# A change to a kernel

A Trainium2 kernel in Tile. Each change is traced through the code before it is run; then its result is given, and at the end why.

## The inputs

From the reference program:

~~~python
D_MODEL = 2048
BATCH = 1
SEQ = 256
DEPTH = 1
HEAD_DIM = 128
N_HEADS_TOTAL = D_MODEL // HEAD_DIM
N_DIFF_HEADS = N_HEADS_TOTAL // 2
N_MOBA_HEADS = N_HEADS_TOTAL - N_DIFF_HEADS
DIFF_SUB = HEAD_DIM // 2
DIFF_W = N_DIFF_HEADS * HEAD_DIM
MOBA_W = N_MOBA_HEADS * HEAD_DIM
MIX_W = DIFF_W + MOBA_W
IN_COLS = 3 * DIFF_W + 3 * MOBA_W
ROPE_THETA = 500000.0
ROT_FRACTION = 4
MOBA_BLOCK = 256
MOBA_TOPK = 3
MOBA_Q_CHUNK = 32
DIFF_Q_CHUNK = 128
FFN_DIM = 5632
CONV_W = 3
LN_EPS = 1e-5
RMS_EPS = 1e-5
DEEPNORM_ALPHA = (2.0 * DEPTH) ** 0.25
DEEPNORM_BETA = (8.0 * DEPTH) ** -0.25
DIFF_SCALE = DIFF_SUB ** -0.5
MOBA_SCALE = HEAD_DIM ** -0.5
kernel_name = "hymba_diffattn_moba_convffn_deepnorm"
_drawn_inputs = setup_inputs
def setup_inputs(seed: int = 0) -> dict:
    key = jax.random.key(seed)
    ks = jax.random.split(key, 16)
    f32 = jnp.float32
    x = jax.random.normal(ks[0], (BATCH, SEQ, D_MODEL), f32)
    w_in = jax.random.normal(ks[1], (DEPTH, D_MODEL, IN_COLS), f32) * D_MODEL ** -0.5
    col_scale = np.ones((IN_COLS,), np.float32)
    col_scale[2 * DIFF_W:3 * DIFF_W] = DEEPNORM_BETA
    col_scale[3 * DIFF_W + 2 * MOBA_W:] = DEEPNORM_BETA
    w_in = w_in * jnp.asarray(col_scale)
    lambda_q1 = jax.random.normal(ks[2], (DEPTH, DIFF_SUB), f32) * 0.1
    lambda_k1 = jax.random.normal(ks[3], (DEPTH, DIFF_SUB), f32) * 0.1
    lambda_q2 = jax.random.normal(ks[4], (DEPTH, DIFF_SUB), f32) * 0.1
    lambda_k2 = jax.random.normal(ks[5], (DEPTH, DIFF_SUB), f32) * 0.1
    subln_g = 1.0 + 0.02 * jax.random.normal(ks[6], (DEPTH, HEAD_DIM), f32)
    w_out = jax.random.normal(ks[7], (DEPTH, MIX_W, D_MODEL), f32) * (MIX_W ** -0.5 * DEEPNORM_BETA)
    ln1_g = 1.0 + 0.02 * jax.random.normal(ks[8], (DEPTH, D_MODEL), f32)
    ln1_b = 0.02 * jax.random.normal(ks[9], (DEPTH, D_MODEL), f32)
    w_up = jax.random.normal(ks[10], (DEPTH, D_MODEL, 2 * FFN_DIM), f32) * (D_MODEL ** -0.5 * DEEPNORM_BETA)
    conv_w = jax.random.normal(ks[11], (DEPTH, CONV_W, FFN_DIM), f32) * CONV_W ** -0.5
    conv_b = 0.02 * jax.random.normal(ks[12], (DEPTH, FFN_DIM), f32)
    w_down = jax.random.normal(ks[13], (DEPTH, FFN_DIM, D_MODEL), f32) * (FFN_DIM ** -0.5 * DEEPNORM_BETA)
    ln2_g = 1.0 + 0.02 * jax.random.normal(ks[14], (DEPTH, D_MODEL), f32)
    ln2_b = 0.02 * jax.random.normal(ks[15], (DEPTH, D_MODEL), f32)
    return {"x": x, "w_in": w_in, "lambda_q1": lambda_q1, "lambda_k1": lambda_k1,
            "lambda_q2": lambda_q2, "lambda_k2": lambda_k2, "subln_g": subln_g,
            "w_out": w_out, "ln1_g": ln1_g, "ln1_b": ln1_b, "w_up": w_up,
            "conv_w": conv_w, "conv_b": conv_b, "w_down": w_down,
            "ln2_g": ln2_g, "ln2_b": ln2_b}
def setup_inputs(seed=0):
    import zlib
    import numpy as np
    out = dict(_drawn_inputs(seed))
    spreads = {}
    factors = {'lambda_k2': 6.342,
     'subln_g': 22.26,
     'ln1_g': 7.716,
     'ln1_b': 7.487,
     'conv_b': 8.0,
     'ln2_g': 7.737,
     'ln2_b': 7.666}
    for name, (base, spread) in spreads.items():
        noise = np.random.default_rng([zlib.crc32(name.encode()), seed]).standard_normal(out[name].shape)
        drawn = base * np.exp(spread * noise) if base else spread * noise
        out[name] = __import__('jax').numpy.asarray(drawn.astype(out[name].dtype))
    for name, factor in factors.items():
        out[name] = (out[name] * factor).astype(out[name].dtype)
    return out
~~~

## The kernel

This version passes the check below. Parts that the changes do not touch are left out, as marked.

~~~python
import math
from contextlib import ExitStack
import numpy as np
import concourse.bass as bass
import concourse.tile as tile
from concourse import mybir
from concourse.masks import make_identity
from concourse._compat import with_exitstack
F32 = mybir.dt.float32
F32R = mybir.dt.float32r
AF = mybir.ActivationFunctionType
ALU = mybir.AluOpType
P = 128
D = 2048
S = 256
HD = 128
NH = 16
NDIFF = 8
# ... lines 19 to 21 left out
FT = FFN // P
# ... lines 23 to 25 left out
ALPHA = 2.0 ** 0.25
DIFF_SCALE = SUB ** -0.5
MOBA_SCALE = HD ** -0.5
LAM_INIT = 0.8 - 0.6 * math.exp(0.0)
MASKED = -3.0e38
C_G1, C_B1, C_W, C_CB, C_SG = 0, KT, 2 * KT, 2 * KT + 3 * FT, 2 * KT + 4 * FT
N_COLS = C_SG + 1
PAIRED = 2
WARM = 10
PAIRED_END = 4
PT = FT // 2
# ... lines 37 to 44 stand in the diff
    nc = tc.nc
    PE, DVE, ACT, POOL, SP = nc.tensor, nc.vector, nc.scalar, nc.gpsimd, nc.sync
    def pool(name, bufs=1, space=None):
        kw = {} if space is None else {"space": space}
        return ctx.enter_context(tc.tile_pool(name=name, bufs=bufs, **kw))
    keep = pool("keep")
    splits = pool("splits", 6)
    work = pool("work", 2)
    psum = pool("psum", 1, bass.MemoryType.PSUM)
    dram = pool("dram", 1, bass.MemoryType.DRAM)
    ctx.enter_context(tc.manual_schedule())
    bank = [psum.tile([P, 512], F32, name=f"bank{i}") for i in range(8)]
    loaded, parts, waiting = {}, {}, {}
    stream = []
    for n in range(2):
        for p in range(VP):
            stream.append(("v", p, n, None))
    for h in range(NH):
        stream.append(("q", h, 0, a["w_qk"][h, 0]))
        stream.append(("k", h, 0, a["w_qk"][h, 1]))
    for half in range(2):
        for j in range(8):
            stream.append(("o", half, j, a["w_o"][half, j]))
    for f in range(FT):
        stream.append(("g", f, 0, a["w_u"][f, 0]))
        stream.append(("u", f, 0, a["w_u"][f, 1]))
    for p in range(PT - 2, PT):
        stream.append(("d", p, 0, p))
    for j, p in enumerate((*range(PT - LATE, PT), PT - LATE - 1, *range(EARLY, PT - LATE - 1))):
        stream.append(("d", p, 1, j))
    NS = len(stream)
    first_q = 2 * VP
    first_o = next(i for i, s in enumerate(stream) if s[0] == "o")
    first_u = next(i for i, s in enumerate(stream) if s[0] == "g")
    first_d = next(i for i, s in enumerate(stream) if s[0] == "d")
    def pieces(i, half=None):
        cuts = [0, 2048] if half is None and stream[i][0] != "v" else [0, 1024, 2048]
        both = [(x, y) for x, y in zip(cuts, cuts[1:])]
        return [p for p in both if half is None or p[0] // 1024 == half]
# ... lines 84 to 86 left out
    def raw_tile(last=False):
        n = turn.pop(0)
        if not last:
            turn.append(n)
        return keep.tile([P, 2048], F32, name="raw", tag=f"raw{n}"), n
    def load_down(t, p, n):
        b = t.rearrange("p (b c) -> p b c", c=512)
        src = [a["w_d"][2 * p + k][:, n * 1024:(n + 1) * 1024].rearrange("p (b c) -> p b c", c=512) for k in range(2)]
        SP.dma_start(b[:, 0:4:3], src[0])
        SP.dma_start(b[:, 1:3], src[1])
    def load(i):
# ... lines 98 to 110 left out
        for x, y in pieces(i):
            if stream[i][0] == "v":
                _, p, n, _ = stream[i]
# ... lines 114 to 119 left out
    def by_dma(i, half):
        kind, h, _, _ = stream[i]
        return kind == "k" and h < NDIFF and half == 1
    def split(i, half, both=None):
# ... lines 124 to 126 left out
        if both is None:
            o = MOVE_AT if stream[i][0] in "vod" or i - first_u in (0, 1) else 0
            hi, lo = (splits.tile([P, 1088], F32R, name=n)[:, o:o + 1024] for n in ("hi", "lo"))
        else:
            hi, lo = both[:, half], both[:, 2 + half]
        for x, y in pieces(i, half):
# ... lines 133 to 135 left out
            if by_dma(i, half):
                ACT.activation(lo[:, s], t[:, x:y], AF.Copy, scale=-1.0)
                POOL.dma_start(lo[:, s], t[:, x:y], accum_op=ALU.add)
            ACT.activation(hi[:, s], t[:, x:y], AF.Copy)
            if not by_dma(i, half):
                DVE.tensor_tensor(lo[:, s], t[:, x:y], hi[:, s].bitcast(F32), ALU.subtract)
        parts[i, half] = (hi, lo)
    def split_hi(i, half):
# ... lines 144 to 146 left out
        hi, lo = (splits.tile([P, 1088], F32R, name=n)[:, o:o + 1024] for n in ("hi", "lo"))
        t = loaded[i] if half == 0 else loaded.pop(i)
        ACT.activation(hi, t[:, half * 1024:half * 1024 + 1024], AF.Copy)
        parts[i, half] = (hi, lo)
        waiting[i, half] = t
    def split_lo(i, half):
        if (i, half) in waiting:
            hi, lo = parts[i, half]
            t = waiting.pop((i, half))
            DVE.tensor_tensor(lo, t[:, half * 1024:half * 1024 + 1024], hi.bitcast(F32), ALU.subtract)
    def split_first(i):
        t = loaded.pop(i)
        for c in range(2):
            parts[i, c] = tuple(splits.tile([P, 1088], F32R, name=n)[:, MOVE_AT:MOVE_AT + 1024] for n in ("hi", "lo"))
        for k in range(2):
            split_x(2 * i + k, 2 * i + k + 1)
            for c in range(2):
                hi, lo = (x[:, k * 512:k * 512 + 512] for x in parts[i, c])
                src = t[:, c * 1024 + k * 512:c * 1024 + k * 512 + 512]
                ACT.activation(hi, src, AF.Copy)
                DVE.tensor_tensor(lo, src, hi.bitcast(F32), ALU.subtract)
    def weights(i, x, w):
        hi, lo = parts[i, x // 1024]
        return hi[:, x % 1024:x % 1024 + w], lo[:, x % 1024:x % 1024 + w]
    x2 = keep.tile([P, KT, 2, S], F32R, name="x2", tag="t2")
    xh, xl = x2[:, :, 0], x2[:, :, 1]
    z = keep.tile([P, 2, D], F32, name="z")
    xraw = z.rearrange("p t d -> p (t d)")
    def load_x(k0, k1):
        SP.dma_start(xraw[:, k0 * S:k1 * S], a["xT"][:, k0:k1].rearrange("p k t -> p (k t)"))
    def split_x(k0, k1):
        t = xraw[:, k0 * S:k1 * S].rearrange("p (k t) -> p k t", t=S)
        ACT.activation(xh[:, k0:k1], t, AF.Copy)
        DVE.tensor_tensor(xl[:, k0:k1], t, xh[:, k0:k1].bitcast(F32), ALU.subtract)
    cst = {}
    FOUR = {"cos_d": 0, "sin_d": 1, "mask": 2}
    def load_table(n):
        t = cst["four"][:, FOUR[n]] if n in FOUR else keep.tile([P, S], F32, name=n)
        SP.dma_start(t, a[n])
        cst[n] = t
    def load_consts():
        cst["four"] = keep.tile([P, 4, S], F32, name="four")
        for n in ("cos_d", "sin_d", "mask"):
            load_table(n)
        lam4 = cst["four"][:, 3].rearrange("p (a b) -> p a b", b=SUB)
        vec = keep.tile([P, N_COLS], F32, name="vec")
        SP.dma_start(vec, a["vecs"])
        cst["vec"] = vec
        src = a["lams"]
        SP.dma_start(lam4, bass.AP(tensor=src.tensor, offset=src.offset, ap=[[0, P], [SUB, 4], [1, SUB]]))
        ident = keep.tile([P, P], F32, name="ident")
        make_identity(nc, ident)
        cst["ident"] = ident
        half = keep.tile([P, 2], F32, name="half")
        POOL.memset(half, -0.5)
        cst["half"] = half
        cst["lam4"] = lam4
    def lambdas():
        vec, lam4 = cst["vec"], cst["lam4"]
        pr = keep.tile([P, 2, SUB], F32, name="pr", tag="sin_m")
        DVE.tensor_tensor(pr[:, 0], lam4[:, 0], lam4[:, 1], ALU.mult)
        DVE.tensor_tensor(pr[:, 1], lam4[:, 2], lam4[:, 3], ALU.mult)
        ls = keep.tile([P, 4], F32, name="ls")
        DVE.reduce_sum(ls[:, 0:2], pr, axis=mybir.AxisListType.X)
        ACT.activation(ls[:, 2:4], ls[:, 0:2], AF.Exp)
        nlam = keep.tile([P, 2], F32, name="nlam")
        DVE.tensor_tensor(nlam[:, 0:1], ls[:, 3:4], ls[:, 2:3], ALU.subtract)
        DVE.tensor_scalar(nlam[:, 1:2], nlam[:, 0:1], -LAM_INIT, None, op0=ALU.add)
        cst["nlam"] = nlam[:, 1:2]
        sg = keep.tile([P, 1], F32, name="sg")
        DVE.tensor_scalar(sg, vec[:, C_SG:C_SG + 1], 1.0 - LAM_INIT, None, op0=ALU.mult)
        cst["sg"] = sg
    def mm(out, lhsT, rhs, start, stop):
        PE.matmul(out, lhsT, rhs, start=start, stop=stop)
    def mm_feature(dst, i, t2):
        for k in range(KT):
            if k == KT // 2:
                middle(i)
            wh, wl = weights(i, k * P, P)
            mm(dst, wh, t2[:, k].rearrange("p j t -> p (j t)"), k == 0, False)
            mm(dst[:, 0:S], wl, t2[:, k, 0], False, k == KT - 1)
    def added(dst, src):
        ACT.activation(dst, src[:, S:2 * S], AF.Copy)
        DVE.tensor_tensor(dst, src[:, 0:S], dst, ALU.add)
    def mm_token(dst, i, x, ah, al, first, last):
        w = [weights(i, x + c * 512, 512) for c in range(len(dst))]
        for c, d in enumerate(dst):
            mm(d, ah, w[c][0], first, False)
        for c, d in enumerate(dst):
            mm(d, ah, w[c][1], False, False)
        for c, d in enumerate(dst):
            mm(d, al, w[c][0], False, last)
    heads = {}
    def head(j, h):
        if j not in heads:
            heads[j] = keep.tile([P, NH, S], F32R, name=("mh", "ml")[j], tag=("ma", "mb")[j])
        return heads[j][:, h]
    vals = keep.tile([P, 4, 2, 512], F32, name="val", tag="big")
    att = {}
    after = {}
    LATER = 9
    def at(step, fn, *args, rank=LATER):
        after.setdefault(step, []).append((rank, len(after.get(step, ())), fn, args))
    e_tile, e_count = {}, [0, 0]
    def e_place(j, dtype=F32):
        if dtype not in e_tile:
            e_tile[dtype] = keep.tile([P, 6, 3 * P], dtype, name="e", tag="e")
        n = e_count[j] % 3
        e_count[j] += 1
# ... lines 256 to 262 stand in the diff
        if j == 0:
            att[h] = work.tile([P, 2, S], F32, name="m1")
        added(att[h][:, j], qk_bank(h, j))
    def rope(h):
        qk = att[h]
        if h < NDIFF:
            c, s = cst["cos_d"], cst["sin_d"]
            mask = [(j + 8) % 16 if j < 16 else j for j in range(32)]
        else:
            c, s = cst["cos_m"], cst["sin_m"]
            mask = [(j + 16) % 32 for j in range(32)]
        c, s = (t.unsqueeze(1).broadcast_to([P, 2, S]) for t in (c, s))
        sh = work.tile([P, 2, S], F32, name="sh", bufs=1)
        DVE.stream_shuffle(sh.rearrange("p j t -> p (j t)"), qk.rearrange("p j t -> p (j t)"), mask)
        DVE.tensor_tensor(qk, qk, c, ALU.mult)
        DVE.tensor_tensor(sh, sh, s, ALU.mult)
        DVE.tensor_tensor(qk, qk, sh, ALU.add)
    def products(h):
        qk = att.pop(h)
        n = 2 if h < NDIFF else 1
# ... lines 283 to 290 left out
    def scores(h):
        n = 2 if h < NDIFF else 1
        scale = DIFF_SCALE if h < NDIFF else MOBA_SCALE
        mx = work.tile([P, 4], F32, name="mx")
        nm = work.tile([P, 4], F32, name="nm")
        es = []
        for j in range(n):
            e = e_place(j)
            sb = score_banks(h)[j]
            for t, (o, w) in enumerate(((0, P), (P, 2 * P))):
                DVE.tensor_tensor_reduce(
                    e[:, o:o + w], sb[:, o:o + w], cst["mask"][:, 2 * P - w:], scale=1.0, scalar=MASKED,
                    op0=ALU.add, op1=ALU.max, accum_out=mx[:, 2 * j + t:2 * j + t + 1])
            es.append(e)
        DVE.tensor_scalar(nm[:, :2 * n], mx[:, :2 * n], -scale, None, op0=ALU.mult)
        att[h] = es, nm, scale
    def exps(h):
        es, nm, scale = att[h]
        n = len(es)
        sm = work.tile([P, 4], F32, name="sm")
# ... lines 311 to 316 left out
    def probs(h):
        es, sm = att[h]
        n = len(es)
        rs = work.tile([P, 4], F32, name="rs")
        DVE.reciprocal(rs[:, :2 * n], sm[:, :2 * n])
        if n == 2:
            DVE.tensor_scalar(rs[:, 2:4], rs[:, 2:4], cst["nlam"], None, op0=ALU.mult)
        p = es[0]
        for t, (o, w) in enumerate(((0, P), (P, 2 * P))):
            if n == 2:
                DVE.tensor_scalar(es[1][:, o:o + w], es[1][:, o:o + w], rs[:, 2 + t:3 + t], None, op0=ALU.mult)
                DVE.scalar_tensor_tensor(p[:, o:o + w], p[:, o:o + w], rs[:, t:t + 1], es[1][:, o:o + w],
                                         op0=ALU.mult, op1=ALU.add)
            else:
                DVE.tensor_scalar(p[:, o:o + w], p[:, o:o + w], rs[:, t:t + 1], None, op0=ALU.mult)
        att[h] = p
# ... lines 333 to 342 stand in the diff
        src = OB[:, S:2 * S]
        hi, lo = head(0, h), head(1, h)
        if scale is None:
            ACT.activation(hi, src, AF.Copy)
            DVE.tensor_tensor(lo, src, hi.bitcast(F32), ALU.subtract)
        else:
            ACT.activation(hi, src, AF.Copy, scale=scale)
            DVE.scalar_tensor_tensor(lo, src, scale, hi.bitcast(F32), op0=ALU.mult, op1=ALU.subtract)
    def out_diff(h):
        pt, v = att[h], vals[:, h // 4]
        c = slice((h % 4) * HD, (h % 4 + 1) * HD)
        mm(OB[:, 0:P], pt[:, 0:P], v[:, 0, c], True, True)
        mm(OB[:, P:2 * P], pt[:, P:2 * P], v[:, 0, c], True, False)
        mm(OB[:, P:2 * P], pt[:, 2 * P:3 * P], v[:, 1, c], False, True)
    def out_norm(h):
        on = work.tile([P, S], F32, name="on")
        ss = work.tile([P, 2], F32, name="ss")
        rr = work.tile([P, 2], F32, name="rr")
        for t in range(2):
            o = slice(t * P, (t + 1) * P)
            ACT.activation(on[:, o], OB[:, o], AF.Square, accum_out=ss[:, t:t + 1])
        DVE.tensor_scalar(ss, ss, 1.0 / HD, RMS_EPS, op0=ALU.mult, op1=ALU.add)
        POOL.tensor_tensor(rr, ss, cst["half"], ALU.pow)
        att[h] = on, rr
    def out_scaled(h):
        on, rr = att[h]
        for t in range(2):
            o = slice(t * P, (t + 1) * P)
            ACT.activation(on[:, o], OB[:, o], AF.Copy, scale=rr[:, t:t + 1])
        att[h] = on
    def out_diff_t(h):
        on = att.pop(h)
        for t in range(2):
            PE.transpose(OB[:, S + t * P:S + (t + 1) * P], on[:, t * P:(t + 1) * P], cst["ident"])
    def out_moba(h):
        pt, v = att.pop(h), vals[:, h // 4]
        c = slice((h % 4) * HD, (h % 4 + 1) * HD)
        mm(OB[:, S:2 * S], v[:, 0, c], pt[:, 0:S], True, False)
        mm(OB[:, S + P:2 * S], v[:, 1, c], pt[:, S:S + P], False, True)
    gb = {}
    stats = {}
    def load_gb(which, both):
        for j, n in enumerate(("g", "b")):
            t = both[:, j]
            src = a[f"ln{which}_{n}"]
            SP.dma_start(t, bass.AP(tensor=src.tensor, offset=src.offset, ap=[[0, P], [1, D]]))
            gb[n] = t
    def z_piece(t, c, src, ln, w=512, alpha=ALPHA):
        s = slice(c * w, (c + 1) * w)
        DVE.scalar_tensor_tensor(z[:, t, s], z[:, t, s], alpha, src, op0=ALU.mult, op1=ALU.add)
        if (ln, t) not in stats:
            stats[ln, t] = work.tile([P, D // w, 6], F32, name=f"st{w}")
        DVE.bn_stats(stats[ln, t][:, c], z[:, t, s])
    def ln_stats(t, ln):
        mv = work.tile([P, 2], F32, name="mv")
        ve = work.tile([P, 1], F32, name="ve")
        rstd = work.tile([P, 1], F32, name="rstd")
        DVE.bn_aggr(mv, stats[ln, t].rearrange("p c s -> p (c s)"))
        DVE.tensor_scalar(ve, mv[:, 1:2], LN_EPS, None, op0=ALU.add)
        POOL.tensor_tensor(rstd, ve, cst["half"][:, 0:1], ALU.pow)
        return mv, rstd
    kept = {}
    def act_ring():
        if "ring" not in kept:
            t = kept["ring"] = keep.tile([P, 4096], F32, name="ring", tag="mb")
            kept["raw"], kept["gb"] = t[:, 1536:3584], t[:, 3584:]
            kept["parts"], kept["sums"] = (dram.tile([PT - LATE, P, 4, S], F32R, name=n) for n in ("dparts", "dsums"))
        return kept["ring"][:, 0:1536].rearrange("p (n k t) -> p n k t", k=2, t=S)
    def act_pair(p):
        return act_ring()[:, p % 3]
    def act_spill(p):
        SP.dma_start(kept["parts"][p].bitcast(F32), side["x"].bitcast(F32))
        if p < EARLY or p in sevens:
            SP.dma_start(kept["sums"][p].bitcast(F32), side["sp"].bitcast(F32))
    def act_back(i):
        if i >= NS or stream[i][2] == 0 or stream[i][1] >= PT - LATE:
            return
        _, p, _, j = stream[i]
        if "back" not in kept:
            kept["back"] = keep.tile([P, 4, 4, S], F32R, name="back", tag="big")
        t = down_slot()[:, 14:].rearrange("p a (b t) -> p (a b) t", t=S) if i == NS - 1 else kept["back"][:, j % 4]
        POOL.dma_start(t, kept["parts"][p])
        for h in range(2):
            aparts[i, h] = t[:, 2 * h], t[:, 2 * h + 1]
        if seven(i):
            if "sback" not in kept:
                kept["sback"] = keep.tile([P, 2, 4, S], F32R, name="sback", tag="mb")
            t = kept["sback"][:, j % 2]
            POOL.dma_start(t, kept["sums"][p])
            sums[i] = [(t[:, 2 * h, k * P:(k + 1) * P], t[:, 2 * h + 1, k * P:(k + 1) * P]) for h in range(2)
                       for k in range(2)]
    def down_slot():
        if "slot" not in kept:
            kept["slot"] = keep.tile([P, 16, 512], F32R, name="slot", tag="t2")
        return kept["slot"]
    gates = {}
    def gate_in(f, g):
        vec = cst["vec"]
        gates[f] = work.tile([P, S], F32, name="gc", tag="on")
        ACT.activation(gates[f], g, AF.Identity, bias=vec[:, C_CB + f:C_CB + f + 1],
                       scale=vec[:, C_W + 2 * FT + f:C_W + 2 * FT + f + 1])
    def gate_taps(f, g):
        gc = gates[f]
        w = [cst["vec"][:, C_W + j * FT + f:C_W + j * FT + f + 1] for j in range(2)]
        DVE.scalar_tensor_tensor(gc[:, 1:], g[:, 0:S - 1], w[1], gc[:, 1:], op0=ALU.mult, op1=ALU.add)
        DVE.scalar_tensor_tensor(gc[:, 2:], g[:, 0:S - 2], w[0], gc[:, 2:], op0=ALU.mult, op1=ALU.add)
    def gate_out(f):
        ACT.activation(gates[f], gates[f], AF.Silu)
    def act_out(f, u):
        DVE.tensor_tensor(act_pair(f // 2)[:, f % 2], u, gates.pop(f), ALU.mult)
    aparts, sums = {}, {}
# ... lines 454 to 459 stand in the diff
        if "ends" not in kept:
            kept["ends"] = keep.tile([P, 6, 3 * P], F32R, name="ends", tag="e")
        n = 2 * (p - PT + LATE) + k
        hi, lo = (work.tile([P, S], F32R, name=g, tag="pt") if (p, k) == (PT - 1, 1) else
                  kept["ends"][:, 3 * j + n, 0:S] for j, g in enumerate(("ah", "al")))
        src = act_pair(p)[:, k]
        ACT.activation(hi, src, AF.Copy)
        DVE.tensor_tensor(lo, src, hi.bitcast(F32), ALU.subtract)
        for j, (kind, q, _, _) in enumerate(stream):
            if kind == "d" and q == p:
                aparts[j, k] = (hi, lo)
    gap = []
    def act_sums(i):
# ... lines 473 to 479 stand in the diff
        DVE.tensor_tensor(f[0][:, 0], a21, a11, ALU.subtract)
        DVE.tensor_tensor(f[0][:, 1], a22, a21, ALU.subtract)
        DVE.tensor_tensor(f[1][:, 0], f[0][:, 1], a11, ALU.add)
        DVE.tensor_tensor(f[1][:, 1], a12, f[1][:, 0], ALU.subtract)
        sums[i] = f
    def act_sums_split(i):
        if stream[i][0] == "d":
            return
        f = sums[i]
        out = []
        for j in range(2):
            if j == 1 and not gap:
                gap.append(work.tile([P, 8], F32, name="gap", bufs=1))
            if j == 0:
                hi, lo = (e_place(k, F32R)[:, 0:S] for k in range(2))
            else:
                hi, lo = (work.tile([P, S], F32R, name=n, tag=g) for n, g in (("wh", "pt"), ("wl", "on")))
            hi, lo = (x.rearrange("p (k t) -> p k t", t=P) for x in (hi, lo))
            ACT.activation(hi, f[j], AF.Copy)
            DVE.tensor_tensor(lo, f[j], hi.bitcast(F32), ALU.subtract)
            out += [(hi[:, k], lo[:, k]) for k in range(2)]
        sums[i] = out
    blocks = {}
    def blocks_raw(i):
        kind, p, n, _ = stream[i]
        t = loaded[i].rearrange("p (b c) -> p b c", c=512)
# ... lines 506 to 525 stand in the diff
        for j in js:
            DVE.tensor_tensor(lo[:, 3 + j], f[j % 2 if j < 2 else 0], hi[:, 3 + j].bitcast(F32), ALU.subtract)
    def blocks_whole(i):
        if stream[i][0] == "d":
            hi, lo, _ = blocks[i]
            t = raws_of.pop(i).rearrange("p (b c) -> p b c", c=512)
            ACT.activation(hi[:, 0:3], t[:, 0:3], AF.Copy)
            DVE.tensor_tensor(lo[:, 0:3], t[:, 0:3], hi[:, 0:3].bitcast(F32), ALU.subtract)
    raws_of = {}
    def blocks_sum(i, j):
        t = loaded[i].rearrange("p (b c) -> p b c", c=512)
        f = blocks[i][2]
        _, b21, b22, _ = ORDER[stream[i][0]]
        DVE.tensor_tensor(f[0], t[:, b21 if j else b22], f[0], ALU.subtract)
        if j == 1:
            raws_of[i] = loaded.pop(i)
    def blocks_hi(i, j):
        hi, _, f = blocks[i]
# ... lines 544 to 549 stand in the diff
        if key in total:
            mm(dst, lhs, rhs, n == 1, n == total[key])
    def mm_three(key, dst, lhs, rhs):
        for x, y in ((0, 0), (0, 1), (1, 0)):
            mm_count(key, dst, lhs[x], rhs[y])
    def mm_d(i, t, cs, k):
        kind, _, n, _ = stream[i]
        ts = slice(t * P, (t + 1) * P)
        ah, al = (x[:, ts] for x in aparts[i, k])
        w = [weights(i, 1024 * c + 512 * k if kind == "v" else (1536 * c if k == 0 else 512 + 512 * c), 512) for c in cs]
        for lhs, j in ((ah, 0), (ah, 1), (al, 0)):
            for c, wc in zip(cs, w):
                mm_count((kind, n, t, c), CB[t][c], lhs, wc[j])
    def mm_pair(i, c, k):
        kind, _, n, _ = stream[i]
        ah, al = aparts[i, k]
        w = weights(i, 1024 * c + 512 * k, 512)
        for lhs, j in ((ah, 0), (al, 0), (ah, 1)):
# ... lines 568 to 574 stand in the diff
        a11, a12, a22 = (h0[:, 0:P], l0[:, 0:P]), (h1[:, 0:P], l1[:, 0:P]), (h1[:, P:], l1[:, P:])
# ... lines 576 to 582 stand in the diff
            if m in then:
                then[m]()
    side, raw0 = {}, {}
    jobs = [(1, p, 4 * p + 8, 4) for p in range(EARLY)]
    for p in range(EARLY):
        jobs += [(0, p, 4 * (EARLY + p) + 8, 2), (0, EARLY + p, 4 * (EARLY + p) + 10, 2)]
    def fresh(j):
        return jobs[j][1] >= EARLY or jobs[j][0] == 1
    def by_add(j):
        return fresh(j) or jobs[j - 1][3] == 4
    def steps(u):
        for j, (_, _, first, length) in enumerate(jobs):
# ... lines 595 to 598 left out
    def down_raw(j):
        if j >= len(jobs):
            return
        n, p, _, _ = jobs[j]
        if j % 2 == 0:
            if j == 0:
                side["raw"] = raw_tile(True)
            else:
                side["raw"] = keep.tile([P, 2048], F32, name="raw", tag=f"raw{side['raw'][1]}"), side["raw"][1]
            raw0[j] = side["raw"][0]
        else:
            raw0[j] = kept["raw"]
# ... lines 611 to 613 left out
    def operands(j):
        if fresh(j):
            return side["x"], side["sp"]
        if "more" not in side:
            t = keep.tile([P, 2304], F32R, name="more", tag="e")
            side["more"] = [t[:, o:o + 1024].rearrange("p (a t) -> p a t", t=S) for o in (0, 1024)]
        return side["more"]
    def act_reload(j):
        if j >= len(jobs) or fresh(j):
            return
        for t, src in zip(operands(j), (kept["parts"], kept["sums"])):
            POOL.dma_start(t, src[jobs[j][1]])
    def down_tiles():
        side["t"] = keep.tile([P, 2, 4, 512], F32R, name="tslot", tag="ma")
        side["f"] = [work.tile([P, 512], F32, name="tf", tag="m1") for _ in range(2)]
        side["s"] = [keep.tile([P, 2, P], F32, name="sf", tag=g) for g in ("cos_m", "sin_m")]
        side["sp"] = keep.tile([P, 4, S], F32R, name="sp", tag="four")
        side["sh"], side["sl"] = shares(side["sp"])
    def shares(sp):
        return ([sp[:, 2 * j + i].rearrange("p (k t) -> p k t", t=P) for j in range(2)] for i in range(2))
    def t_hi(j, f):
        ACT.activation(side["t"][:, 0, j], f, AF.Copy)
    def t_lo(j, f):
        DVE.tensor_tensor(side["t"][:, 1, j], f, side["t"][:, 0, j].bitcast(F32), ALU.subtract)
    def s_hi(j):
        ACT.activation(side["sh"][j], side["s"][j], AF.Copy)
    def s_lo(j):
        DVE.tensor_tensor(side["sl"][j], side["s"][j], side["sh"][j].bitcast(F32), ALU.subtract)
    def down_act_sums(p):
        x, f = act_pair(p), side["s"]
        DVE.tensor_tensor(f[0], x[:, :, P:2 * P], x[:, 0].rearrange("p (t c) -> p t c", c=P), ALU.subtract)
        DVE.tensor_tensor(f[1][:, 0], f[0][:, 1], x[:, 0, 0:P], ALU.add)
        DVE.tensor_tensor(f[1][:, 1], x[:, 1, 0:P], f[1][:, 0], ALU.subtract)
    def down_products(j):
        t, r = side["t"], side["r"]
        x, sp = operands(j)
        sh, sl = shares(sp)
        n = "early" if jobs[j][0] else 0
        (s3, s1), (s2, s4) = ([(sh[j][:, k], sl[j][:, k]) for k in range(2)] for j in range(2))
        a11, a12, a22 = ((x[:, k], x[:, k + 1]) for k in (0, 2, 2))
        a11, a12, a22 = ([y[:, c:c + P] for y in b] for b, c in ((a11, 0), (a12, 0), (a22, P)))
        for m, lhs, w, b in ((5, s1, t, 0), (7, s3, t, 1), (6, s2, t, 2), (4, a22, t, 3), (1, a11, r, 0), (2, a12, r, 1),
                             (3, s4, r, 2)):
            at_ = {2: (0, 0), 3: (0, 1), 4: (1, 0)}.get(m)
            key, dst = (("d", n, m), MB[m]) if at_ is None else (("d", n, *at_), CB[at_[0]][at_[1]])
            for y, z_ in ((0, 0), (0, 1), (1, 0)):
                yield key, dst, lhs[y], w[:, z_, b]
    for kind, pairs in (("v", VP), ("d", PT)):
        for n in range(2):
            np_ = pairs - (PAIRED_END + EARLY if kind == "d" and n == 1 else 0)
            n7 = len(SEVEN[kind][n])
            for m in MB:
                total[kind, n, m] = 3 * n7
            for t in range(2):
                for c in range(2):
                    total[kind, n, t, c] = 6 * (np_ - n7) + (3 * n7 if (t, c) != (1, 1) else 0)
                    if kind == "d" and n == 1 and (t, c) != (1, 1):
# ... lines 671 to 676 stand in the diff
        load(i)
    for i in range(WARM):
        mm(bank[7], idle[:, 0:P], idle, True, True)
    for i in range(2):
        split_first(i)
        load(4 + i)
    split(2, 0)
    def begin(i):
        urgent(i)
        j = i + 2
        if j < NS and seven(j):
            blocks_raw(j)
            act_sums(j)
        elif j - 1 < NS and seven(j - 1):
# ... lines 691 to 702 left out
    def middle(i):
        urgent(i + 0.5)
        if i + 2 < NS and seven(i + 2):
            blocks_lo(i + 2, 0)
            blocks_sum(i + 2, 0)
            blocks_lo(i + 2, 1)
            act_sums_split(i + 2)
            blocks_hi(i + 2, 0)
            split(i + 3, 0)
            blocks_lo(i + 2, 2)
        elif i + 3 < NS and not seven(i + 3):
            split(i + 3, 0)
        pending(i + 0.5)
    def urgent(i):
        for _, _, fn, args in sorted((x for x in after.get(i, ()) if x[0] < LATER), key=lambda x: x[:2]):
# ... lines 718 to 722 left out
    def done(i):
        for half in range(2):
            parts.pop((i, half))
    def value(n, t, c):
        return vals[:, 2 * n + c, t]
    def v_shared(n):
        v = {(t, c): value(n, t, c) for t in range(2) for c in range(2)}
        u = work.tile([P, 512], F32, name="tf", tag="m1")
        ACT.activation(u, MB[1], AF.Copy)
        for t, c, m in ((0, 1, 5), (1, 1, 5), (0, 0, 0), (None, None, 6), (0, 1, 0), (None, None, 7), (1, 0, 0), (1, 1, 0)):
            dst = u if t is None else v[t, c]
            DVE.tensor_tensor(dst, dst, MB[m] if m else u, ALU.add)
    def v_copy(n, t, c):
        ACT.activation(value(n, t, c), CB[t][c], AF.Copy)
    def run_v(i):
        _, p, n, _ = stream[i]
        for k in range(2):
            aparts[i, k] = xh[:, 2 * p + k], xl[:, 2 * p + k]
        if i == first_q - 1:
            v_copy(1, 1, 1)
            mm_seven(i, {m: lambda tc=tc: v_copy(1, *tc) for m, tc in ((2, (0, 0)), (3, (0, 1)), (4, (1, 0)))})
            at(i + 1, v_shared, 1)
        elif seven(i):
            mm_seven(i)
        elif i < 2:
            for k in range(2):
                if k == 1:
                    middle(i)
                for c in range(2):
                    mm_pair(i, c, k)
            done(i)
        else:
            for c in range(2):
                if c == 1:
# ... lines 757 to 759 left out
                    middle(i)
                for k in range(2):
                    mm_pair(i, c, k)
            done(i)
        if i == VP - 1:
            for t in range(2):
                at(i + 1, v_copy, 0, t, 1, rank=0)
        for k in range(2):
            aparts.pop((i, k))
    def run_a(i):
        kind, h, _, _ = stream[i]
        j = "qk".index(kind)
        mm_feature(qk_bank(h, j), i, x2)
        done(i)
        if i < first_o - 1:
            at(i + 1, qk_out, h, j, rank=2)
        else:
            qk_out(h, j)
# ... lines 778 to 798 stand in the diff
            run_v(i)
        else:
            run_a(i)
        if i == 8:
            load_consts()
        if i == 11:
            lambdas()
        if i == 14:
            SP.dma_start(z, a["x"])
        if i == 14:
            load_table("cos_m")
            load_table("sin_m")
    def mm_o(i, kk, t):
        _, half, j, _ = stream[i]
        ts = slice(t * P, (t + 1) * P)
        h = 2 * j + kk
        mm_token(bank[4 * half + 2 * t:4 * half + 2 * t + 2], i, kk * 1024, head(0, h)[:, ts], head(1, h)[:, ts],
                 h == 0, h == NH - 1)
    def mm_o_columns(i, t, c):
        _, half, j, _ = stream[i]
        ts = slice(t * P, (t + 1) * P)
        for kk in range(2):
# ... lines 821 to 826 stand in the diff
        if i == last[0] - 1:
# ... lines 828 to 842 stand in the diff
    vec = cst["vec"]
    def normed(t, mv, rstd, c):
        s = slice(c * 512, (c + 1) * 512)
        DVE.tensor_scalar(z[:, t, s], z[:, t, s], mv[:, 0:1], rstd, op0=ALU.subtract, op1=ALU.mult)
    hfs = {}
    def h_transposed(t, c):
        b = bank[c + 4 * (t == 1 and c > 1)]
        hf = work.tile([P, 4, P], F32, name="hf", tag="m1")
        for kk in range(4):
            k = 4 * c + kk
            PE.transpose(b[:, kk * P:(kk + 1) * P], z[:, t, k * P:(k + 1) * P], cst["ident"])
        for kk in range(4):
            k = 4 * c + kk
            ACT.activation(hf[:, kk], b[:, kk * P:(kk + 1) * P], AF.Identity, scale=vec[:, C_G1 + k:C_G1 + k + 1],
                           bias=vec[:, C_B1 + k:C_B1 + k + 1])
        hfs[t, c] = hf
        if t == 0 and c > 0:
            ACT.activation(hh[:, 4 * c:4 * c + 4, t * P:(t + 1) * P], hf, AF.Copy)
# ... lines 861 to 863 left out
        hi = hh[:, 4 * c:4 * c + 4, ts]
# ... lines 865 to 867 left out
    def mm_first(t, c):
        ts = slice(t * P, (t + 1) * P)
        for kk in range(4):
            k = 4 * c + kk
            wh, wl = weights(first_u + k // 8, k % 8 * S, S)
            dst = bank[4 + t][:, 0:S]
            mm(dst, hh[:, k, ts], wh, k == 0, False)
            mm(dst, hh[:, k, ts], wl, False, False)
            mm(dst, hl[:, k, ts], wh, False, k == KT - 1)
    first_g = {}
    def first_out(t):
        u = work.tile([P, S], F32, name="u0", tag="pt")
        ACT.activation(u, bank[4 + t][:, 0:S], AF.Copy)
        first_g[t] = u
    def first_t(t):
        u = first_g.pop(t)
        for j in range(2):
            o = j * S + t * P
            PE.transpose(bank[0][:, o:o + P], u[:, j * P:(j + 1) * P], cst["ident"])
    split(first_u, 1)
    for j in range(4, 6):
# ... lines 889 to 904 stand in the diff
    mm_o_columns(last[1], 1, 1)
# ... lines 906 to 912 stand in the diff
    h_transposed(0, 3)
    mm_first(0, 0)
    normed(1, mv, rstd, 0)
    h_split(0, 2)
    normed(1, mv, rstd, 1)
    mm_first(0, 1)
    h_transposed(1, 0)
    h_split(0, 3)
    mm_first(0, 2)
    normed(1, mv, rstd, 2)
    h_transposed(1, 1)
# ... lines 924 to 940 left out
    for j in range(2):
        split(first_u + 3, j)
        done(first_u + j)
    load(first_u + 7)
    split(first_u + 4, 0)
    def load_piece(r):
        c, j = divmod(r, 2)
        src = a["ln1_g" if j == 0 else "ln1_b"]
        SP.dma_start(kept["gb"], bass.AP(tensor=src.tensor, offset=src.offset + c * 512, ap=[[0, P], [1, 512]]))
    def h_piece(r, t):
        c, j = divmod(r, 2)
        y = z[:, t, c * 512:(c + 1) * 512]
        if j == 0:
            DVE.scalar_tensor_tensor(y, y, ALPHA, kept["gb"], op0=ALU.mult, op1=ALU.mult)
        else:
            DVE.scalar_tensor_tensor(y, kept["gb"], ALPHA, y, op0=ALU.mult, op1=ALU.add)
    halves = {}
    def up_copy(i):
        t = work.tile([P, 2, S], F32, name="ub", tag="sh", bufs=1)
        ACT.activation(t.rearrange("p j t -> p (j t)"), up_bank(i), AF.Copy)
        halves[i] = t
    def up_bank(i):
        j = i - first_u
        return bank[j if j < 8 else 3]
    def up_sum(i):
        u = halves[i]
        DVE.tensor_tensor(u[:, 0], u[:, 0], u[:, 1], ALU.add)
        return u[:, 0]
    def up_products(i):
        dst = up_bank(i)
        for k in range(KT):
# ... lines 972 to 975 left out
            mm(dst, wh, h2[:, k].rearrange("p j t -> p (j t)"), k == 0, False)
            mm(dst[:, 0:S], wl, h2[:, k, 0], False, k == KT - 1)
    def cuts(j, u):
        _, _, first, length = jobs[j]
        c = (0, 9, 21) if length == 2 else (0, 5, 10, 15, 21)
        return c[u - first], c[u - first + 1]
    def z_add(n, t, c, src):
        s = slice((2 * n + c) * 512, (2 * n + c + 1) * 512)
        DVE.tensor_tensor(z[:, t, s], z[:, t, s], src, ALU.add)
    def shared_out(n, part):
        if part == 0:
            kept["u"] = work.tile([P, 512], F32, name="u", tag="sh", bufs=1)
        u = kept["u"]
        if part == 0:
            ACT.activation(u, MB[1], AF.Copy)
            z_add(n, 0, 1, MB[5])
            z_add(n, 1, 1, MB[5])
            z_add(n, 0, 0, u)
            DVE.tensor_tensor(u, MB[6], u, ALU.add)
        else:
            z_add(n, 0, 1, u)
            DVE.tensor_tensor(u, MB[7], u, ALU.add)
# ... lines 998 to 1001 left out
    def early_out(part):
        u = kept["gb"]
        if part == 0:
            z_add(1, 0, 1, MB[5])
            z_add(1, 1, 1, MB[5])
            ACT.activation(u, MB[6], AF.Copy)
            z_add(1, 0, 1, MB[6])
        elif part == 1:
            DVE.tensor_tensor(u, MB[7], u, ALU.add)
            z_add(1, 1, 0, u)
            z_add(1, 1, 1, u)
            z_add(1, 1, 0, CB[1][0])
# ... lines 1014 to 1166 left out
    def mm_d_end(j):
        for i in last:
            for k in range(2):
                wh, wl = weights(i, 1536 - 512 * k + j * 256, 256)
                ah, al = (x[:, P:2 * P] for x in aparts[i, k])
                dst = MB[5 + j][:, 0:256]
# ... lines 1173 to 1175 left out
    for part in range(2):
        at(first_d + LATE + part, shared_out, 0, part)
    for i in range(first_d, NS - PAIRED_END):
        begin(i)
        _, p, n, j = stream[i]
        if i == last[0] - 1:
            act_back(last[3])
            ends = (down_slot()[:, 0:8].rearrange("p (a b) c -> p a (b c)", b=2),
                    keep.tile([P, 4, 1024], F32R, name="end", tag="mb"))
# ... lines 1185 to 1362 left out
~~~

## The check

Each version is built for the chip and then run in the instruction-level simulator with its race detector on. The run must end, and the outputs must be finite and agree with the reference within bounds. A version can fail by a data race, a semaphore race, a deadlock, NaN or inf, wrong values, a read of memory that it has not written, or a refusal by the build. The simulator fills memory that was never written with NaN and refuses most reads of bytes that still belong to an earlier tile. Tile gives a tile its slot at its first write; tiles of one tag take their slots in the order in which the code first writes them, while other ready work may be reordered; a deadlock over slots is found when the kernel is built. The race detector takes semaphore waits and drains, with what follows from them, as order. Queue order serves between TensorE's matmuls and transposes, except in the row-tile case below; on another engine it does not order a compute instruction's write after an earlier compute instruction's read, whatever the distance. It also counts as data races, when nothing orders them, two engines on one PSUM bank and 32-partition quadrant, reads included; two matmuls from different row tiles of one tiling mode into one bank and quadrant; and two Pool instructions in which different Q7 cores both read or both write the same 16 partitions, the cores being counted from each operand's start partition. A wait on an engine's compute instruction covers its earlier compute instructions. Most reads of SBUF or PSUM bytes last written under another tensor's name are refused, padding included.

## Change 1, to the kernel above

~~~diff
--- before.py
+++ after.py
@@ -37,8 +37,8 @@
 VP = KT // 2
 LATE = 2
 EARLY = 10
-SEVEN = {"v": ((), range(1, 8, 3)), "d": (range(PT - LATE), (4,))}
-ORDER = {"v": (1, 0, 2, 3), "d": (0, 1, 2, 3)}
+SEVEN = {"v": ((), range(1, 8, 3)), "d": (range(PT - LATE), (4,)), "o": ((5,), (3,))}
+ORDER = {"v": (1, 0, 2, 3), "d": (0, 1, 2, 3), "o": (2, 0, 1, 3)}
 MOVE_AT = 8
 @with_exitstack
 def hymba_layer(ctx: ExitStack, tc: tile.TileContext, a: dict):
@@ -256,7 +256,9 @@
         return e_tile[dtype][:, 3 * j + n]
     def score_banks(h):
         return (bank[2], bank[3]) if h < NDIFF and h % 2 else (bank[4], bank[5])
-    TB, OB = bank[6], bank[7]
+    OB = bank[7]
+    def probs_bank(h):
+        return bank[5 if h == NDIFF else 6]
     def qk_bank(h, j):
         return bank[3 if h == j == 0 else (j + 1) % 2]
     def qk_out(h, j):
@@ -333,10 +335,10 @@
     def probs_t(h):
         p = att[h]
         for j in range(3):
-            PE.transpose(TB[:, j * P:(j + 1) * P], p[:, j * P:(j + 1) * P], cst["ident"])
+            PE.transpose(probs_bank(h)[:, j * P:(j + 1) * P], p[:, j * P:(j + 1) * P], cst["ident"])
     def probs_out(h):
         pt = work.tile([P, 3 * P], F32, name="pt")
-        ACT.activation(pt, TB[:, 0:3 * P], AF.Copy)
+        ACT.activation(pt, probs_bank(h)[:, 0:3 * P], AF.Copy)
         att[h] = pt
     def mixed(h, scale):
         scale = cst["sg"] if scale else None
@@ -454,6 +456,8 @@
     sevens = [p for kind, p, n, j in stream if (kind, n) == ("d", 1) and j in SEVEN["d"][1]]
     def seven(i):
         kind, p, n, j = stream[i]
+        if kind == "o":
+            return n in SEVEN["o"][p]
         return kind in SEVEN and (j if kind == "d" else p) in SEVEN[kind][n] and (kind, n) != ("d", 0)
     def split_act(i, k):
         _, p, n, _ = stream[i]
@@ -473,7 +477,15 @@
         kind, p, _, _ = stream[i]
         if kind == "d":
             return
-        x = [xraw[:, k * S:(k + 1) * S] for k in (2 * p + 1, 2 * p)]
+        if kind == "o":
+            j = 2 * stream[i][2]
+            if "hraw" not in kept:
+                kept["hraw"] = keep.tile([P, 4, S], F32, name="hraw", tag="four")
+            x = kept["hraw"][:, 0:2]
+            DVE.tensor_tensor(x, heads[0][:, j:j + 2].bitcast(F32), heads[1][:, j:j + 2].bitcast(F32), ALU.add)
+            x = [x[:, k] for k in (1, 0)]
+        else:
+            x = [xraw[:, k * S:(k + 1) * S] for k in (2 * p + 1, 2 * p)]
         f = work.tile([P, 2, 2, P], F32, name="vf", tag="sh", bufs=1)
         f = [f[:, 0], f[:, 1]]
         a11, a21, a12, a22 = (x[k][:, t * P:(t + 1) * P] for k in range(2) for t in range(2))
@@ -506,20 +518,24 @@
         if kind == "d":
             slot = down_slot()
             hi, lo = slot[:, 0:7], slot[:, 7:14]
+        elif kind == "o":
+            if "oslot" not in kept:
+                kept["oslot"] = keep.tile([P, 16, 512], F32R, name="oslot", tag="t2")
+            hi, lo = kept["oslot"][:, 0:7], kept["oslot"][:, 7:14]
         else:
             lo = keep.tile([P, 7, 512], F32R, name="vlo", tag="ma")
             hi = keep.tile([P, 7, 512], F32R, name="vhi", tag="mb")
         b11, _, b22, b12 = ORDER[kind]
         f = [work.tile([P, 512], F32, name="tf", tag="m1") for _ in range(2)]
         blocks[i] = (hi, lo, f)
-        if kind == "v":
+        if kind in "vo":
             ACT.activation(lo[:, 0:3], t[:, 0:3], AF.Copy, scale=-1.0)
             POOL.dma_start(lo[:, 0:3], t[:, 0:3], accum_op=ALU.add)
         DVE.tensor_tensor(f[0], t[:, b11], t[:, b12], ALU.subtract)
         DVE.tensor_tensor(f[1], t[:, b12], t[:, b22], ALU.add)
         for j in range(2):
             ACT.activation(hi[:, 3 + j], f[j], AF.Copy)
-        if kind == "v":
+        if kind in "vo":
             ACT.activation(hi[:, 0:3], t[:, 0:3], AF.Copy)
     def blocks_lo(i, *js):
         hi, lo, f = blocks[i]
@@ -544,6 +560,7 @@
         ACT.activation(hi[:, 5 + j], f[0], AF.Copy)
     CB = ((bank[0], bank[1]), (bank[2], bank[3]))
     MB = {1: bank[4], 5: bank[5], 6: bank[6], 7: bank[7]}
+    MO = ({1: bank[7], 5: bank[5], 6: bank[6], 7: bank[4]}, {1: bank[3], 5: bank[0], 6: bank[2], 7: bank[1]})
     counts, total = {}, {}
     def mm_count(key, dst, lhs, rhs):
         n = counts[key] = counts.get(key, 0) + 1
@@ -568,7 +585,11 @@
             for t in range(2):
                 mm_count((kind, n, t, c), CB[t][c], lhs[:, t * P:(t + 1) * P], w[j])
     def mm_seven(i, then={}):
-        kind, _, n, _ = stream[i]
+        kind, p, n, _ = stream[i]
+        cb, mb = CB, MB
+        if kind == "o":
+            n, mb = p, MO[p]
+            cb = [[bank[4 * p + 2 * t + c] for c in range(2)] for t in range(2)]
         hi, lo, _ = blocks.pop(i)
         s3, s1, s2, s4 = sums.pop(i)
         (h0, l0), (h1, l1) = (aparts[i, k] for k in ((0, 1) if kind == "d" else (1, 0)))
@@ -576,7 +597,7 @@
         b11, b21, b22, _ = ORDER[kind]
         for m, lhs, b in ((5, s1, 3), (7, s3, 4), (6, s2, 5), (4, a22, 6), (1, a11, b11), (2, a12, b21), (3, s4, b22)):
             t, c = {2: (0, 0), 3: (0, 1), 4: (1, 0)}.get(m, (None, None))
-            key, dst = ((kind, n, m), MB[m]) if t is None else ((kind, n, t, c), CB[t][c])
+            key, dst = ((kind, n, m), mb[m]) if t is None else ((kind, n, t, c), cb[t][c])
             if m == 4:
                 middle(i)
             mm_three(key, dst, lhs, (hi[:, b], lo[:, b]))
@@ -671,6 +692,12 @@
                         total[kind, n, t, c] += 6 * PAIRED_END
     for m in (*MB, (0, 0), (0, 1), (1, 0)):
         total[("d", "early", m) if m in MB else ("d", "early", *m)] = 3 * EARLY
+    for n in range(2):
+        for m in MO[n]:
+            total["o", n, m] = 3 * len(SEVEN["o"][n])
+        for t in range(2):
+            for c in range(2):
+                counts["o", n, t, c], total["o", n, t, c] = 1, 1 << 20
     idle = keep.tile([P, 512], mybir.dt.bfloat16, name="idle", tag="cos_m")
     DVE.memset(idle, 0.0)
     for i in range(4):
@@ -778,21 +805,22 @@
         if kind == "q":
             return
         at(i + 1, rope, h, rank=2)
-        at(i + 2 if h < NDIFF and h % 2 else i + 4, products, h, rank=1 + h % 2)
-        at(i + 4, scores, h, rank=3)
-        at(i + 4.5, exps, h)
-        at(i + 5, probs, h, rank=0)
-        at(i + 5.5, probs_t, h, rank=0)
-        at(i + 5.5, probs_out, h, rank=0)
+        at(i + 4 if h < NDIFF and h % 2 == 0 else i + 2, products, h, rank=1 + h % 2)
+        i += 2 if h < NDIFF else 0
+        at(i + 2, scores, h, rank=3)
+        at(i + 2.5, exps, h)
+        at(i + 3, probs, h, rank=0)
+        at(i + 3.5, probs_t, h, rank=0)
+        at(i + 3.5, probs_out, h, rank=0)
         if h < NDIFF:
-            at(i + 6, out_diff, h, rank=0)
-            at(i + 6, out_norm, h, rank=1)
-            at(i + 6.5, out_scaled, h, rank=1)
-            at(i + 7, out_diff_t, h, rank=0)
-            at(i + 7, mixed, h, True, rank=3)
-        else:
-            at(i + 6, out_moba, h, rank=0)
-            at(i + 6, mixed, h, False, rank=3)
+            at(i + 4, out_diff, h, rank=0)
+            at(i + 4, out_norm, h, rank=1)
+            at(i + 4.5, out_scaled, h, rank=1)
+            at(i + 5, out_diff_t, h, rank=0)
+            at(i + 5, mixed, h, True, rank=3)
+        else:
+            at(i + 4, out_moba, h, rank=0)
+            at(i + 4, mixed, h, False, rank=3)
     for i in range(first_o):
         begin(i)
         if i < first_q:
@@ -821,6 +849,20 @@
             h = 2 * j + kk
             mm_token([bank[4 * half + 2 * t + c]], i, (kk * 2 + c) * 512, head(0, h)[:, ts], head(1, h)[:, ts],
                      h == 0, h == NH - 1)
+    def o_shared(n, part):
+        if part == 0:
+            kept["ou"] = [work.tile([P, 512], F32, name="tf", tag="m1") for _ in range(2)]
+            kept["ou"].append(work.tile([P, 512], F32, name="u", tag="sh", bufs=1))
+        a, b, c = kept["ou"]
+        if part == 0:
+            ACT.activation(a, MO[n][1], AF.Copy)
+            DVE.tensor_tensor(b, MO[n][6], a, ALU.add)
+            DVE.tensor_tensor(c, MO[n][7], b, ALU.add)
+        adds = (((0, 1, MO[n][5], ALPHA), (1, 1, MO[n][5], ALPHA), (0, 0, a, ALPHA)) if part == 0 else
+                ((0, 1, b, 1.0), (1, 0, c, ALPHA), (1, 1, c, 1.0)))
+        for t, c, src, alpha in adds:
+            y = z[:, t, (2 * n + c) * 512:(2 * n + c + 1) * 512]
+            DVE.scalar_tensor_tensor(y, y, alpha, src, op0=ALU.mult, op1=ALU.add)
     last = range(first_u - PAIRED, first_u)
     for i in range(first_o, last[0]):
         begin(i)
@@ -828,15 +870,24 @@
             both = keep.tile([P, 4, 1024], F32R, name="both", tag="big")
             split(first_u + 1, 0, both)
             split(first_u + 1, 1, both)
-        mm_o(i, 0, 1)
-        mm_o(i, 0, 0)
-        middle(i)
-        mm_o(i, 1, 1)
-        mm_o(i, 1, 0)
-        done(i)
-        if first_o + 8 <= i < first_o + 12:
-            n = i - first_o - 8
-            at(i + 1, z_piece, n // 2, n % 2, bank[n], 1)
+        if seven(i):
+            for kk in range(2):
+                aparts[i, kk] = head(0, 2 * stream[i][2] + kk), head(1, 2 * stream[i][2] + kk)
+            mm_seven(i)
+        else:
+            mm_o(i, 0, 1)
+            mm_o(i, 0, 0)
+            middle(i)
+            mm_o(i, 1, 1)
+            mm_o(i, 1, 0)
+            done(i)
+        n, j = stream[i][1:3]
+        if j == SEVEN["o"][n][-1]:
+            for part in range(2):
+                at(i + 1 + part / 2, o_shared, n, part, rank=0)
+        if i == first_o + 8:
+            for n in range(4):
+                at(first_o + 9 + n // 2, z_piece, n // 2, n % 2, bank[n], 1, 512, 1.0)
     assert not [k for k in after if k <= last[0]], after
     h2 = keep.tile([P, KT, 2, S], F32R, name="h2", tag="t2")
     hh, hl = h2[:, :, 0], h2[:, :, 1]
@@ -889,16 +940,16 @@
         load(first_u + j)
     for i in last:
         mm_o_columns(i, 0, 0)
-    z_piece(0, 2, bank[4], 1)
+    z_piece(0, 2, bank[4], 1, 512, 1.0)
     for i in last:
         mm_o_columns(i, 0, 1)
-    z_piece(0, 3, bank[5], 1)
+    z_piece(0, 3, bank[5], 1, 512, 1.0)
     mv, rstd = ln_stats(0, 1)
     for i in last:
         mm_o_columns(i, 1, 0)
     for c in range(4):
         normed(0, mv, rstd, c)
-    z_piece(1, 2, bank[6], 1)
+    z_piece(1, 2, bank[6], 1, 512, 1.0)
     mm_o_columns(last[0], 1, 1)
     h_transposed(0, 0)
     h_transposed(0, 1)
@@ -906,7 +957,7 @@
     for i in last:
         done(i)
     h_split(0, 0)
-    z_piece(1, 3, bank[7], 1)
+    z_piece(1, 3, bank[7], 1, 512, 1.0)
     h_transposed(0, 2)
     mv, rstd = ln_stats(1, 1)
     h_split(0, 1)
~~~

### Trace

1. The hunks, in order.
- `SEVEN` and `ORDER` gain "o": half 0 with j=5, half 1 with j=3.
- `TB` becomes `probs_bank(h)`: bank 5 for head 8, bank 6 otherwise. `probs_t` and `probs_out` follow it.
- `seven(i)` gains an "o" branch indexed `SEVEN["o"][half]`.
- `act_sums` builds `hraw` (tag "four", [P,4,S]) from `heads`.
- `blocks_raw` gains `oslot` (tag "t2") and takes the copy path for "vo".
- `MO`, `mm_seven` and the totals: new bank maps and preset counts.
- The attention steps are shortened.
- `o_shared` is new (tags "m1" and "sh"). The "o" loop calls `mm_seven`.
- The `z_piece` calls for banks 0 to 7 take alpha 1.0.

2. Which stream items turn seven? With half 0, j=5 the index is first_o+5; with half 1, j=3 it is first_o+8+3 = first_o+11. `middle(i)` calls `act_sums_split(i + 2)`, so it runs for them in the middle of first_o+3 and first_o+9. `begin(i)` calls `blocks_raw(j)` and `act_sums(j)` with j = i+2, at the start of the same items.

3. Are the operands of the sums ready? `hraw` reads heads 10 and 11 at begin(first_o+3) and heads 6 and 7 at begin(first_o+9). Head 15 is the last: its k item is first_o-1, so `mixed` comes at first_o+3, and heads 10 and 11 come before it in the stream. The mask in "four" is last read by `scores(15)` at first_o+1, before `hraw` is first written. The first write covers `hraw[:, 0:2]` and the reads stay within it. This closes.

4. Do the algebra and layout fit? An "o" item has columns `kk * 1024 + c * 512`, that is block 2·kk+c. `ORDER["o"] = (2, 0, 1, 3)` gives b11 = (kk=1, c=0), b21 = (0,0), b22 = (0,1), b12 = (1,1). `mm_seven` takes `aparts` in order (1, 0), so a11 is kk=1, and `act_sums` uses `x[:, k] for k in (1, 0)`. These agree. Blocks 0 to 2 are the three raw blocks that `(1, b11), (2, b21), (3, b22)` need. Each `MO` key has total 3, so n==1 starts and n==3 stops. The (t,c) keys begin with count 1, so they never start afresh and add to a bank that j=0 started. Consistent.

5. Do the PSUM banks collide in time? Half 0 accumulates in banks 0 to 3 and its products use 7, 5, 6, 4 at first_o+5. The last attention use of bank 7 is `out_moba(15)` and `mixed(15)` at first_o+3. `o_shared(0, part)` reads them at first_o+6 and first_o+6.5; half 1 first writes banks 4 to 7 at first_o+8. Half 1 uses banks 3, 0, 2, 1 at first_o+11, and the `z_piece` reads of banks 0 to 3 are at first_o+9 and first_o+10. Closed by those step numbers, with semaphores from the framework.

6. Is each z column scaled once by ALPHA? In `o_shared`, (0,1), (1,1) and (0,0) take ALPHA in part 0, (1,0) takes ALPHA in part 1, and (0,1) and (1,1) take 1.0 in part 1. The later `z_piece` takes 1.0. Each of the four blocks is scaled exactly once. The columns `(2 * n + c) * 512` match piece 2n+c.

7. The slots of the reused tags. "t2": `x2` is last read by the products of item first_o-1, and `oslot` is first written in begin(first_o+3); `h2` is created after the "o" loop, so `x2`, `oslot`, `h2` follow one another. "sh": `rope(15)` is at first_o, `vf` at first_o+3, `o_shared`'s "u" at first_o+6; one after another too. "m1": the two "tf" of `blocks_raw` end their use before `o_shared` takes two more.

8. The tag "e" is another one, reached through a line the diff does not print as changed. `act_sums_split` runs for every kind but "d", and for j == 0 it takes
`hi, lo = (e_place(k, F32R)[:, 0:S] for k in range(2))`.
`e_place` does `if dtype not in e_tile: e_tile[dtype] = keep.tile([P, 6, 3 * P], dtype, name="e", tag="e")`, and `keep` has bufs=1. Which tile does an "o" item get?

9. Traced by hand. Items 8 to 15 are ("v", p, 1); p = 1, 4, 7 are seven, items 9, 12, 15. At middle(7), `act_sums_split(9)` finds no F32R entry and makes the first "e" tile; call it E1. Items 12 and 15 use E1 again. The last of these reads is in item 15.

10. Then attention begins: `scores(0)` calls `e_place(j)` with F32. That key is absent, so a second tile of tag "e", E2, is created. It takes the only slot at its first write, the `accum_out` reduction into `e[:, o:o + w]`. All heads 0 to 15 write and read E2, up to `probs_t(15)` at first_o+2.5. Before the change E1 has no access after item 15, so E2 could have the slot.

11. Now at middle(first_o+3) `act_sums_split(first_o+5)` calls `e_place(k, F32R)`. The key F32R is still in `e_tile`, so E1 itself is returned, not a new tile. `ACT.activation(hi, f[j], AF.Copy)` writes E1, and `mm_seven(first_o+5)` reads it as s3 and s1. It happens again for first_o+11. None of the printed lines removes the F32R entry; parts of `begin`, `urgent` and `exps` are left out, and nothing printed suggests they touch `e_tile`.

12. What follows? The release of a tile depends on all its accessors, which for E1 now include the "o" instructions. E2's first write waits for E1's release. The "o" writes of E1 take `f` from `hraw`, made of heads 10 and 11, which come through `scores` and `probs` in E2. So E2 waits for E1, and E1's last use waits for data computed in E2. With one slot the cycle has no way out; it does not depend on timing, and such a cycle over slots is found at the build.

13. Remaining legality. `POOL.dma_start(..., accum_op=ALU.add)` into `oslot` is issued from GpSimd, as the Trainium skill's DMA page requires for an accumulating DMA. `o_shared` gives each VectorE instruction at most one PSUM input, within the PSUM page's limit of one. `probs_bank(8)` being bank 5 is traced by `PE.transpose` and read by ScalarE, both legal.

14. Weighing. The new arithmetic, banks, scales and most tags hold. The reuse of E1 after E2 has taken tag "e" is certain on every schedule and is met at the build, ahead of anything at run time. The forecast is a slot deadlock; the doubt is whether an unseen line renews that entry, or whether the stale access is reported in another form.

Verdict before the run: it deadlocks (chance of passing: 10 in 100).

### Result

The version deadlocked.

~~~text
DeadlockException: Deadlock detected!
Tile e_1081 (needed by I-1082, InstCustomDveAnt from kernel.py::303) is waiting for a slot of tag 'e' (without tag= or offset=, a tile's tag is its name) of pool 'keep' (bufs=1); all of that tag's slots are held by e_451.
Tile raw_1153 (needed by I-1154, InstDMACopy from kernel.py::119) is waiting for a slot of tag 'raw0' of pool 'keep' (bufs=1); all of that tag's slots are held by raw_935.
If the tiles on a line above must be live at the same time, raise bufs= for their tag or give some of them another tag.
  line 1410, in kernel: with tile.TileContext(nc) as tc:
~~~

## Trying a fix

Step 11 of the trace found this: e_451 is the F32R tile of the "v" items, still cached, and e_1081 is the F32 tile that `scores` writes. The raw0 line likely follows. When `e_place` makes one dtype's tile it has to forget the other's.

~~~diff
--- before.py
+++ after.py
@@ -251,4 +251,5 @@
     def e_place(j, dtype=F32):
         if dtype not in e_tile:
+            e_tile.clear()
             e_tile[dtype] = keep.tile([P, 6, 3 * P], dtype, name="e", tag="e")
         n = e_count[j] % 3
~~~

The F32 tile now drops the cached F32R one, whose last reader is item 15, and middle(first_o+3) makes a third tile after `probs_t(15)` at first_o+2.5. The three lifetimes follow one another in one slot of unchanged size, and each operand of width S is wholly written before use. The remaining risk is a fault the deadlock hid, in the left-out parts of `begin` or in the new bank and slot reuse, which read sound on the printed lines. Chance of passing: 80 in 100.

The patched version passed the check.

The run confirms that, with `e_tile.clear()` in `e_place`, the kernel builds and agrees with the reference in the simulator; the patched version was not run on a chip. It cures the fault and gives up no part of the change. The clear adds one allocation, the third tile of tag "e"; the F32 tile was a new allocation before the patch too. The raw0 line, which the try called a likely consequence, is gone too, and no hidden fault showed.

## Why change 1 failed

Tile releases a tile only after all its accessors, and with bufs=1 the next tile of the tag waits for that release at its first write. An access to the older tile that depends on data made through the newer one therefore closes a cycle. Before the change only the "v" items used the F32R tile, all before attention, so its slot was free when `scores` wrote.

On a chip. The build stops while the instructions are being ordered, so no program exists and nothing reaches a chip.

The trace in hindsight. The forecast was right, and by the right cause: steps 8 to 12 found it, and the result settles the doubt about an unseen line renewing the entry. Step 1 says that the attention steps are shortened; that holds for heads 8 to 15 only, since for `h < NDIFF` the added `i += 2` leaves every step where it was. Step 5 is false in one detail: it has `o_shared(0, part)` read the banks at first_o+6.5 too, but every PSUM read stands under part 0, and part 1 adds only the SBUF tiles `b` and `c`. Step 7 follows half 0 alone: that the two "tf" end "before `o_shared` takes two more" holds within each half, but it leaves out that `blocks_raw` for item first_o+11 is called in begin(first_o+9), after `o_shared(0, ...)` at first_o+6. Its list also stops at first_o+6, omitting the second `vf` at first_o+9 and the second "u" at first_o+12. Step 11 rested on left-out parts of `begin`, `urgent` and `exps`. The raw0 line was not foreseen; the patched version, which leaves the raw tiles alone, passed without it.

To carry over. When a change adds a later caller to a helper that caches tiles by key, check whether another key's tile of the same tag with bufs=1 was first written in between; returning the old tile extends its life across that write.
